# A change to a kernel

A Trainium2 kernel in raw Bass. Each change is traced through the code before it is run; then its result is given, and at the end why.

## The inputs

From the reference program:

~~~python
D_MODEL = 1024
BATCH = 1
SEQ = 256
DEPTH = 2
DEC_BATCH = 1
DEC_SEQ = 64
PAST_LEN = 512
CHUNK = 64
EPS = 1e-6
NEG_INF = -1e30
POOL_WINDOWS = (2, 4, 8, 16)
POOL_GROUPS = 4
POOL_GROUP_DIM = D_MODEL // 8
POOL_WIDTH = POOL_GROUPS * POOL_GROUP_DIM
POOL_HIST = 16 - 1
SWA_HEADS = 8
SWA_KV_HEADS = 2
SWA_HEAD_DIM = 64
SWA_GROUP = SWA_HEADS // SWA_KV_HEADS
SWA_WIDTH = SWA_HEADS * SWA_HEAD_DIM
SWA_KV_WIDTH = SWA_KV_HEADS * SWA_HEAD_DIM
WINDOW = 128
WINDOW_CHUNKS = WINDOW // CHUNK
BAND = WINDOW + CHUNK
NUM_BUCKETS = 32
MAX_DISTANCE = 128
MLA_HEADS = 8
MLA_NOPE_DIM = 64
MLA_ROPE_DIM = 32
MLA_QK_DIM = MLA_NOPE_DIM + MLA_ROPE_DIM
MLA_V_DIM = 64
MLA_Q_LORA = 384
MLA_KV_LORA = 256
MLA_WIDTH = MLA_HEADS * MLA_V_DIM
ROPE_THETA = 10000.0
Q_BLOCK = 128
N_BRANCH = 3
D_FF = -(-8 * D_MODEL // (3 * 256)) * 256
OFF_SWA_Q = POOL_WIDTH
OFF_SWA_K = OFF_SWA_Q + SWA_WIDTH
OFF_SWA_V = OFF_SWA_K + SWA_KV_WIDTH
OFF_MLA_Q = OFF_SWA_V + SWA_KV_WIDTH
~~~

The reference program's inputs, by name, type and shape:

~~~text
x_prompt: float32 [1, 256, 1024]
x_sample: float32 [1, 64, 1024]
cache_mla_latent: float32 [2, 1, 512, 256]
cache_mla_krope: float32 [2, 1, 512, 32]
cache_swa_k: float32 [2, 1, 128, 2, 64]
cache_swa_v: float32 [2, 1, 128, 2, 64]
state_pool: float32 [2, 1, 15, 512]
rel_bias: float32 [32, 8]
norm_mix: float32 [2, 1024]
w_in: float32 [2, 1024, 5024]
pool_w: float32 [2, 4, 128, 128]
pool_scale: float32 [2, 512]
swa_q_norm: float32 [2, 64]
swa_k_norm: float32 [2, 64]
swa_sink: float32 [2, 8]
mla_q_norm: float32 [2, 384]
mla_w_qup: float32 [2, 384, 768]
mla_kv_norm: float32 [2, 256]
mla_w_kvup: float32 [2, 256, 1024]
mla_qk_q_norm: float32 [2, 96]
mla_qk_k_norm: float32 [2, 96]
w_branch_pool: float32 [2, 512, 1024]
w_branch_swa: float32 [2, 512, 1024]
w_branch_mla: float32 [2, 512, 1024]
w_out: float32 [2, 1024, 1024]
norm_ffn: float32 [2, 1024]
w_gate_up: float32 [2, 1024, 5632]
w_down: float32 [2, 2816, 1024]
~~~

## The kernel

This version passes the check below. Parts that the changes do not touch are left out, as marked.

~~~python
import math
from contextlib import ExitStack
import concourse.bass as bass
import numpy as np
from concourse import mybir
F32 = mybir.dt.float32
F32R = mybir.dt.float32r
ALU = mybir.AluOpType
ACT = mybir.ActivationFunctionType
AX = mybir.AxisListType
ds = bass.ds
DEPTH, D, SEQ, DEC, PAST = 2, 1024, 256, 64, 512
T = SEQ + DEC
# ... lines 14 to 17 left out
CHUNK, WINDOW, BAND = 64, 128, 192
MH, QK, NOPE, ROPE = 8, 96, 64, 32
ROWS = NOPE + 2 * ROPE
# ... lines 21 to 24 left out
POOLS = (2, 4, 8, 16)
# ... lines 26 to 37 left out
NT = 131
QT = 6
ITEMS, SW_ITEMS = 9, 5
# ... lines 41 to 51 left out
def item_tile(i):
    return T_ATT + (4 + 3 * i if i < SW_ITEMS else BR_GATES + SW_ITEMS + 6 * (i - SW_ITEMS) + 5)
N_KV, N_Q, N_SWK, NNORM = 0, 1, 2, 3
NSTAT = NNORM + 2
C_MIX, C_FFN, C_PS, C_SWQ, C_SWK, C_MQ, C_MKV, C_GQ, C_GK, C_SINK, NPAR = 0, 8, 16, 20, 21, 22, 25, 27, 28, 29, 33
S_COR, S_EPS, S_OWN, NCS = 384, 448, 450, 452
K_ONES, K_BLK, K_ID, K_TAB, K_COR, K_EPS, K_ROW, K_NEG, NCST = 0, 128, 256, 384, 704, 768, 770, 898, 962
TABLE = ((0, 0, 64, 32), (0, 32, 64, 32), (0, 96, 64, 32), (1, 32, 96, 32),
# ... lines 60 to 72 left out
SWA = [(0, 64, 0, 0, None), (0, 128, 0, 0, None), (0, 192, 0, 1, 0), (64, 192, 1, 2, 1), (256, 192, 3, 4, 2)]
class Signals:
    def __init__(self, sem):
# ... lines 76 to 96 left out
        self.high_ready = sem("high_ready")
        self.split_ready = sem("split_ready")
        self.tile_full = sem("tile_full")
# ... lines 100 to 130 left out
        self.sq_mq = sem("sq_mq")
        self.mq_stat = sem("mq_stat")
# ... lines 133 to 147 left out
        self.own_parts = sem("own_parts")
        self.own_ready = sem("own_ready")
        self.kn_zero = sem("kn_zero")
        self.q_plain = sem("q_plain")
        self.q_sine = sem("q_sine")
        self.q_pair = sem("q_pair")
# ... lines 154 to 159 stand in the diff
        self.p_norm = sem("p_norm")
        self.pt_full = sem("pt_full")
        self.pt_copied = sem("pt_copied")
        self.pt_copied_act = sem("pt_copied_act")
        self.yp_high = sem("yp_high")
        self.ya_high = sem("ya_high")
# ... lines 166 to 184 left out
def trunk(nc, w_all, x_in, par_in, cst_in, rb_in, oh_in, lat_in, kr_in, swk_in, swv_in, hist_in,
          y_out, lat_out, kr_out, k_out, v_out, pool_out, scratch):
    base = [(nc.sbuf_base + 63) // 64 * 64]
    def at(name, shape, dt, offset):
        return nc.alloc_sbuf_tensor_at(name, shape, dt, offset=offset)
# ... lines 190 to 223 left out
    Kt = sb("Kt", [ROWS, MH, NKEY])
    V = sb("V", [128, 7, 512])
    rQ = base[0]
    Q = sb("Q", [ROWS, MH, T])
    rz = base[0]
# ... lines 229 to 231 left out
    base[0] = rz + 10240
    Kn = at("Kn", [128, 2, MH, ROWS], F32, rz)
    sqn = at("sqn", [128, 2, 512], F32, rz + 2 * MH * ROWS * 4)
    Vs = sb("Vs", [128, 5, 128])
    kT = sb("kT", [128, 448])
    qsr = at("qsr", [128, 4, T], F32, rQ)
    kvr = at("kvr", [128, 2, T], F32, rQ)
# ... lines 239 to 244 stand in the diff
    msum = at("msum", [128, 2, T], F32, r1 + (2 * KC + 2) * T * 4)
    gm = at("gm", [128, 2, T], F32, r1 + (2 * KC + 4) * T * 4)
    actH = at("actH", [128, FC, T], F32R, r1)
    actL = at("actL", [128, FC, T], F32R, r1 + FC * T * 4)
    r2 = base[0]
    G = sb("G", [128, 16, T])
    yAH = sb("yAH", [128, 8, T], F32R)
    yAL = sb("yAL", [128, 8, T], F32R)
    Ps = sb("Ps", [128, 4, BAND])
    PTs = sb("PTs", [128, 512])
    o = r2
# ... lines 256 to 276 left out
    o += NKEY * 4
    stdk = at("stdk", [128, 2, T], F32, o + 2 * KP * 4)
    sqm = at("sqm", [128, 4, T], F32, o)
    krn = at("krn", [128, KB, ROPE], F32, o)
    krs = at("krs", [128, KB, ROPE], F32, o + KB * ROPE * 4)
    ssq = at("ssq", [128, KB, MH], F32, o + 2 * KB * ROPE * 4)
    rk = at("rk", [128, KB, MH], F32, o + 2 * KB * ROPE * 4 + KB * MH * 4)
# ... lines 284 to 289 stand in the diff
    fab = at("fab", [128, 2, T], F32, r2 + 6 * T * 4)
    fp = at("fp", [128, 2, T], F32, r2 + 8 * T * 4)
    rb = at("rb", [32, 8], F32, rQ + 7 * T * 4)
    onehot = at("onehot", [32, 256], F32, rQ + 7 * T * 4 + 64)
    psum = nc.alloc_psum_tensor("psum", [128, 8, 512], F32)
    s = Signals(nc.alloc_semaphore)
    raw_ready = [nc.alloc_semaphore(f"raw_ready{i}") for i in range(RING)]
# ... lines 297 to 306 left out
    def col(c, l, rows=slice(0, 128), n=1):
        return par[rows, ds(l * NPAR + c, n)]
    ones = cst[:, K_ONES:K_ONES + 128]
    blk = cst[:, K_BLK:K_BLK + 128]
    ident = cst[:, K_ID:K_ID + 128]
    own = cst[:, S_OWN:S_OWN + 2]
# ... lines 313 to 378 left out
    def _(sp):
# ... lines 380 to 398 left out
        for i in range(1, EARLY):
            for q in range(RING):
# ... lines 401 to 405 left out
                if 4 <= n < 12:
                    table, row, at_row, rows = TABLE[n - 4]
                    sp.dma_start((cos, sin)[table][row:row + rows, :],
                                 cst_in[at_row:at_row + rows, K_TAB:K_TAB + T]).then_inc(s.tab_in, 16)
# ... lines 410 to 442 left out
    def _(pe):
        mm = nc.tensor.matmul
# ... lines 445 to 514 left out
        def rope_columns(l):
# ... lines 516 to 520 left out
            last.then_inc(s.tile_full, 1)
        def key_rows(l, kb):
# ... lines 523 to 529 left out
            elif kb == CACHED:
                pe.wait_ge(s.tile_free, l * NT + T_QL + 2)
# ... lines 532 to 545 left out
        def value_rows(l, kb):
# ... lines 547 to 551 left out
            elif kb == CACHED:
                pe.wait_ge(s.tile_free, l * NT + T_QL + 3)
# ... lines 554 to 565 left out
        def turn_keys(l, kb):
            pe.wait_ge(s.kn_rope, l * KB + kb + 1)
            pe.wait_ge(s.kn_ready, l * KB + kb + 1)
            for h in range(MH):
# ... lines 570 to 574 left out
                rows = fresh(kb)
# ... lines 576 to 579 left out
        def scores(l, i, part=0):
# ... lines 581 to 586 left out
            if i == SW_ITEMS and part == 0:
                pe.wait_ge(s.tile_free, l * NT + T_Q + MH)
                pe.wait_ge(s.q_pair, 4 * l + 4)
            if i < 5:
                k0, nk, _, _, _ = SWA[i]
                for tp in range(2):
                    for h in range(2):
                        for kv in range(2):
                            rows, half = slice(kv * 64, kv * 64 + 64), slice(h * 64, h * 64 + 64)
                            last = mm(psum[half, kv, tp * BAND:tp * BAND + nk], qw[rows, tp, i, half],
                                      kT[rows, k0:k0 + nk], start=True, stop=True)
                last.then_inc(s.s_full, 1)
                return
            def sample():
                for j in range(2):
                    for hq in range(2):
                        h = 2 * (i - 5) + hq
                        last = mm(psum[hq * 64:hq * 64 + 64, 2 + j, 0:SK], Q[:, h, SEQ:T],
                                  Kt[:, h, SEQ + j * SK:SEQ + (j + 1) * SK], start=True, stop=True)
                return last
            def prompt():
                for b, (bank, c0, _) in enumerate(PCHUNK):
                    nk = (b + 1) * CHUNK
                    for hq in range(2):
                        h = 2 * (i - 5) + hq
                        last = mm(psum[hq * 64:hq * 64 + 64, bank, c0:c0 + nk], Q[:, h, b * CHUNK:b * CHUNK + CHUNK],
                                  Kt[:, h, 0:nk], start=True, stop=True)
                return last
            if i == SW_ITEMS:
# ... lines 616 to 623 left out
        def turn(l, i):
            if i == 0:
                pe.wait_ge(s.mq_root, l + 1)
            pe.wait_ge(s.p_norm, l * ITEMS + i + 1)
            tr = nc.tensor.transpose
            if i < 5:
# ... lines 630 to 636 stand in the diff
                        c = 2 * kv * BAND + 128
                        last = tr(psum[:, 3, kv * 128:kv * 128 + 128], flat[:, c:c + 128], ident)
            else:
                for b, c0 in enumerate(TURNED):
                    tr(psum[:, b // 3, b % 3 * 128:b % 3 * 128 + 128], Pm[:, c0:c0 + 128], ident)
                for kk in range(4):
                    last = tr(psum[:, 2, kk * 128:kk * 128 + 128], Pm[:, 128 + kk * 128:256 + kk * 128], ident)
            last.then_inc(s.pt_full, 1)
# ... lines 645 to 651 stand in the diff
            if i == SW_ITEMS - 1:
                pe.wait_ge(s.tile_free, l * NT + t - 2)
            if i < 5:
# ... lines 655 to 684 stand in the diff
                    mm(psum[rows[hq], b, 128:256], V[:, 1, cols[hq]], pt[:, 4:6, rows[hq]], start=False, stop=True)
                for kk in range(5):
                    for hq in range(2):
                        c = 768 + kk * 128 + hq * 64
                        p = PTm[:, c:c + 64] if kk < 4 else pt[:, 0, rows[hq]]
                        last = mm(psum[rows[hq], b, SEQ:T], V[:, (3, 4, 5, 6, 2)[kk], cols[hq]], p,
                                  start=kk == 0, stop=kk == 4)
            last.then_inc(s.tile_full, 1)
        def gate(l, g):
            if g == BR_GATES:
                pe.wait_ge(s.tile_free, l * NT + item_tile(SW_ITEMS - 1) + 1)
            dense(l, gate_unit(g), gate_tile(g))
        def branch(l, u, t, yh, yl, k0):
            pe.wait_ge(s.split_ready, l * NU + u + 1)
            for m2 in range(2):
                open_tile(l, t + m2)
                for k in range(4):
                    last = products(psum[:, tbank(t + m2), 0:T], u % RING, (4 * m2 + k) * 128, 128,
                                    yh[:, k0 + k, :], yl[:, k0 + k, :], k == 0, k == 3)
                last.then_inc(s.tile_full, 1)
        def ffn_pair(l, j, q0):
            for q in (q0, q0 + 1):
                t = T_FFN + q
                pe.wait_ge(s.tile_free, l * NT + j * 4 + (t - 3))
# ... lines 709 to 713 left out
                last.then_inc(s.tile_full, 1)
        pe.wait_ge(s.warm_zero, 1)
        for _ in range(WARM):
            mm(psum[:, tbank(3), 0:T], ssum[:, 0:128], ssum[:], start=True, stop=True)
        for l in range(DEPTH):
# ... lines 719 to 725 left out
            if l == 0:
                pe.wait_ge(s.rb_in, 32)
                mm(psum[0:8, 3, 256:512], rb[:], onehot[:], start=True, stop=True).then_inc(s.brel_mm, 1)
# ... lines 729 to 755 left out
            pe.wait_ge(s.tile_free, l * NT + T_SV + 1)
            pe.wait_ge(s.cache_v, 16 * l + 16)
            for half in range(2):
                t = T_TV + half
                open_tile(l, t)
                for e, c0 in enumerate((VBLK[0:3], VBLK[3:5])[half]):
                    last = nc.tensor.transpose(psum[:, tbank(t), e * 128:e * 128 + 128], vT[:, c0:c0 + 128], ident)
                last.then_inc(s.tile_full, 1)
            pe.wait_ge(s.std_ready, l * NSTAT + NSTAT - 1)
            for tp in range(2):
                pe.wait_ge(s.sq_swq, 4 * l + 2 * tp + 2)
                for i in range(SW_ITEMS):
                    c = 32 + 4 * i + tp
                    for h in range(2):
                        half = slice(h * 64, h * 64 + 64)
                        last = mm(psum[half, 3, c:c + 3:2], sqw[:, tp, i, half], blk[:, 0:65:64], start=True, stop=True)
                last.then_inc(s.swq_stat, 1)
            pe.wait_ge(s.split_ready, l * NU + U_PW + 1)
            for g in range(4):
# ... lines 775 to 777 left out
                products(psum[:, tbank(t), 0:T], U_PW % RING, g * 128, 128, dH[:, g, :], dL[:, g, :], True, True) \
                    .then_inc(s.tile_full, 1)
            pe.wait_ge(s.cq_ready, 3 * l + 3)
            for q in range(QT):
                t = T_Q + q
                open_tile(l, t)
                pe.wait_ge(s.split_ready, l * NU + U_QUP + q // 2 + 1)
                for c in range(3):
                    e = 8 * (q // 2) + 3 * (q % 2) + c
                    last = products(psum[:, tbank(t), 0:T], (U_QUP + e // 8) % RING, (e % 8) * 128, 128,
                                    cqH[:, c, :], cqL[:, c, :], c == 0, c == 2)
                last.then_inc(s.tile_full, 1 if q < QT - 1 else MH - QT + 1)
            if l == 0:
# ... lines 791 to 804 stand in the diff
                gate(l, 3 + 2 * i)
                turn(l, i)
                scores(l, i + 1)
                values(l, i)
            for j in range(4):
                i = SW_ITEMS + j
                scores(l, i, part=1)
# ... lines 812 to 816 left out
            for r in range(4):
# ... lines 818 to 820 left out
                if r == 0:
                    pe.wait_ge(s.tile_free, l * NT + item_tile(ITEMS - 1) + 1)
# ... lines 823 to 832 left out
            pe.wait_ge(s.tile_free, l * NT + T_FFN - 2)
            two_dense(l, U_FFN, (tbank(T_FFN), tbank(T_FFN + 1)), AH, AL, s.h_ready, 16 * l + 8, s.tile_full,
# ... lines 835 to 839 left out
            for half in range(2):
                if half == 1:
                    pe.wait_ge(s.tile_free, l * NT + NT)
# ... lines 843 to 857 left out
    def _(act):
        A = nc.scalar.activation
        def high(l, u):
# ... lines 861 to 865 left out
            if U_QUP <= u < U_QUP + 3:
                for out, src in qup_pieces(u, raw, WH):
                    ins = nc.scalar.copy(out, src)
                ins.then_inc(s.high_ready, 1)
                return
            nc.scalar.copy(home(u)[0], raw[:, u % RING, :]).then_inc(s.high_ready, 2 if u == U_QL else 1)
        def rope_half(l):
            act.wait_ge(s.tile_full, l * NT + T_KR + 1)
            nc.scalar.copy(krt[64:128, 1, :], psum[0:64, tbank(T_KR), 0:T]).then_inc(s.kr_half, 1)
# ... lines 875 to 881 left out
        def cached_high(l, part):
            keys = (slice(T, T + 128), slice(T + 128, NKEY))[part]
            act.wait_ge(s.cache_lat[part], 16 * l + 16)
            nc.scalar.copy(ckvH[:, :, keys], ckv[:, :, keys]).then_inc(s.ckv_cache_high, 1)
        def norm_chunk(l, which, k, high=True, square=True):
            if high:
                act.wait_ge(s.x_ready, 16 * l + 8 * which + k + 1)
                A(AH[:, k, :], X[:, k, :], ACT.Copy, scale=col((C_MIX, C_FFN)[which] + k, l)).then_inc(s.h_high, 1)
            if square:
                if k >= 4:
                    act.wait_ge(s.sq_used, 16 * l + 8 * which + k - 3)
                A(SQ[:, k % 4, :], X[:, k, :], ACT.Square).then_inc(s.sq_ready, 1)
        def window_query(l, t):
            act.wait_ge(s.tile_free, l * NT + T_SQ + t + 1)
# ... lines 896 to 899 left out
        def root(l, n, rows, width, count, e=eps):
# ... lines 901 to 906 left out
            A(stdk[0:rows, n % 2, 0:width], psum[0:rows, sbank(idx), 0:width], ACT.Sqrt, scale=1.0 / count,
              bias=e[0:rows]).then_inc(s.std_ready, 1)
        def rope_rows(l, part):
# ... lines 910 to 912 left out
            nc.scalar.copy(krn[:, b0:b1, :], src).then_inc(s.kr_rows, 1)
            A(krs[:, b0:b1, :], src, ACT.Square).then_inc(s.kr_square, 1)
        def key_square(l, kb):
# ... lines 916 to 918 left out
            A(sqn[:, kb % 2, :], psum[:, kbank(kb), :], ACT.Square).then_inc(s.k_square, 1)
        def value_copy(l, kb):
            rows = fresh(kb)
            act.wait_ge(s.v_full, l * KB + kb + 1)
            nc.scalar.copy(V[rows, VSLOT[kb], :], psum[rows, kbank(kb) + 1, :]).then_inc(s.v_ready, 1)
        def key_root(l, kb):
# ... lines 925 to 927 left out
            A(rk[:, kb, :], ssq[:, kb, :], ACT.Sqrt, scale=1.0 / QK, bias=krm[:, 1, kb:kb + 1]).then_inc(s.k_std, 1)
        def key_columns(l, kb):
# ... lines 930 to 933 left out
            A(Kt[:, 0:4, KEY0[kb] + r0:KEY0[kb] + 128],
              psum[:, 0, :].rearrange("p (h n) -> p h n", h=4)[:, :, r0:128], ACT.Copy,
              scale=kgain[:]).then_inc(s.kt_act, 1)
        def query_pair(l, n):
            if n % 2:
                act.wait_ge(s.tile_free, l * NT + T_Q + n // 2 + 1)
            else:
                act.wait_ge(s.q_turned, 2 * l + n // 2 + 1)
            nc.scalar.copy(Q[NOPE:ROWS, 2 * n + 1, :], Q[NOPE:ROWS, 2 * n, :]).then_inc(s.q_pair, 1)
        def root_stream(l, which):
            idx = 0 if which == 0 else NSTAT - 1
            act.wait_ge(s.stat_full, l * NSTAT + idx + 1)
            A(stdk[:, 0, 0:T], psum[:, sbank(idx), 0:T], ACT.Sqrt, scale=1.0 / D, bias=eps).then_inc(s.std_ready, 1)
        def gate_tanh(l, g):
            act.wait_ge(s.tile_free, l * NT + gate_tile(g) + 1)
            A(G[:, g, :], G[:, g, :], ACT.Tanh, scale=0.5).then_inc(s.gate_ready, 1)
        def softmax_exp(l, i):
            act.wait_ge(s.s_sub, l * ITEMS + i + 1)
            if i < 5:
                nk = SWA[i][1]
                A(small[:, 12:16], small[:, 8:12], ACT.Exp)
                for t in range(4):
                    ins = A(Ps[:, t, 0:nk], Ps[:, t, 0:nk], ACT.Exp, bias=small[:, 4 + t:5 + t],
                            accum_out=small[:, 16 + t:17 + t])
                ins.then_inc(s.p_ready, 1)
                return
            c = 5 * (i - SW_ITEMS)
            for k, (b, c0, p0) in enumerate(PCHUNK):
                n = (k + 1) * CHUNK
                A(Pm[:, p0:p0 + n], psum[:, b, c0:c0 + n], ACT.Exp, scale=rq[:, c + k:c + k + 1],
                  bias=small[:, 24 + k:25 + k], accum_out=small[:, 8 + k:9 + k])
# ... lines 965 to 973 stand in the diff
            nc.scalar.copy(PTm[:, 768:1280], psum[:, 2, :]).then_inc(s.pt_copied_act, 1)
        def branch_high(l, i):
            act.wait_ge(s.tile_full, l * NT + item_tile(i) + 1)
            if i < 5:
                for tp in range(2):
                    ins = nc.scalar.copy(yAH[:, 2 * tp:2 * tp + 2, i * 64:i * 64 + 64], window_out(i, tp))
                ins.then_inc(s.ya_high, 1)
                return
            nc.scalar.copy(yAH[:, i - 1, :], psum[:, tbank(item_tile(i)), 0:T]).then_inc(s.ya_high, 1)
        def ffn_high(l, j, f_off):
            act.wait_ge(s.fp_ready, l * FC + j * 2 + (f_off + 1))
            A(actH[:, ds(j * 2 + f_off, 1), :].rearrange("p a n -> p (a n)"), fp[:, f_off % 2, :], ACT.Copy,
              scale=0.5).then_inc(s.act_high, 1)
        def ffn_pair(l, j, p, first=False):
            for q in (2 * p, 2 * p + 1):
# ... lines 989 to 991 left out
                else:
                    u = U_FFN + q + LEAD
                    act.wait_ge(raw_ready[u % RING], (l * (NU // RING) + j + (u // RING + 1)) * 16)
                    act.wait_ge(s.tile_full, l * NT + j * 4 + (T_FFN + q))
                    nc.scalar.copy(WH[:, u % RING, :], raw[:, u % RING, :]).then_inc(s.high_ready, 1)
                if q == 2 * p:
                    if not (first and p == 0):
                        ffn_high(l, j, p - 1)
                    act.wait_ge(s.tile_free, l * NT + j * 4 + (T_FFN + 2 * p + 1))
                    A(fth[:, p, :], fa[:, p, :], ACT.Tanh, scale=0.5).then_inc(s.th_ready, 1)
        act.wait_ge(s.warm_zero, 1)
        A(small[:, 31:32], ssum[:, 0:1], ACT.Sqrt)
# ... lines 1004 to 1009 left out
        for l in range(DEPTH):
# ... lines 1011 to 1061 left out
            act.wait_ge(s.tile_free, l * NT + T_KV + 2)
            A(SQ[:, 0:2, :], kvr[:], ACT.Square).then_inc(s.sq_kv, 1)
# ... lines 1064 to 1066 left out
            nc.scalar.copy(ckvH[:, 0, 0:T], ckv[:, 0, 0:T]).then_inc(s.ckv_high, 1)
            act.wait_ge(s.ckv_second, l + 1)
            nc.scalar.copy(ckvH[:, 1, 0:T], ckv[:, 1, 0:T]).then_inc(s.ckv_high, 1)
# ... lines 1070 to 1074 left out
            for kb in range(CACHED, KB):
# ... lines 1076 to 1080 left out
                else:
                    act.wait_ge(s.tile_free, l * NT + T_QL + 3)
                    A(SQ[:, 0:3, :], qlr[:], ACT.Square).then_inc(s.sq_q, 1)
# ... lines 1084 to 1089 left out
            for q in range(10):
# ... lines 1091 to 1093 left out
                if q == 5:
                    act.wait_ge(s.tile_free, l * NT + T_POOL + 4)
# ... lines 1096 to 1098 left out
                    act.wait_ge(s.tile_free, l * NT + T_SK + 1)
                    A(SQ[:, 3, 0:SEQ], kT[:, 0:SEQ], ACT.Square)
                    A(SQ[:, 3, SEQ:T], kT[:, 384:448], ACT.Square).then_inc(s.sq_swk, 1)
# ... lines 1102 to 1110 left out
                if q == 1:
                    act.wait_ge(s.stat_applied, l * NNORM + N_Q + 1)
                    nc.scalar.copy(cqH[:], qlr[:]).then_inc(s.cq_high, 1)
                if 4 <= q < 8:
                    act.wait_ge(s.d_ready, 4 * l + q - 3)
                    nc.scalar.copy(dH[:, q - 4, :], tR[:, (q - 4) % 3, :]).then_inc(s.d_high, 1)
# ... lines 1117 to 1119 left out
            A(rw[:], psum[:, 3, 32:52], ACT.Sqrt, scale=1.0, bias=eps64).then_inc(s.swq_root, 1)
            for g in range(4):
                act.wait_ge(s.tile_full, l * NT + T_PY + g + 1)
                A(yPH[:, g, :], psum[:, tbank(T_PY + g), 0:T], ACT.Copy, scale=col(C_PS + g, l)).then_inc(s.yp_high, 1)
# ... lines 1124 to 1126 left out
            for n in range(4):
                t = T_Q + (1, 3, 4, 5)[n]
                act.wait_ge(s.tile_full, l * NT + t + 1)
                for e in range(2):
                    ins = nc.scalar.copy(Q[0:NOPE, 2 * n + e, :], psum[64 * e:64 * e + 64, tbank(t), 0:T])
                ins.then_inc(s.q_plain, 1)
# ... lines 1133 to 1137 left out
            for g in range(2):
                if g > 0:
                    high(l, U_GATE + g + LEAD)
                act.wait_ge(s.q_plain, 4 * l + 4)
                if g == 0:
                    act.wait_ge(s.stat_applied, l * NNORM + N_SWK + 1)
                else:
                    query_pair(l, 2)
# ... lines 1146 to 1154 stand in the diff
            act.wait_ge(s.cache_k, 16 * l + 16)
# ... lines 1156 to 1162 stand in the diff
            softmax_exp(l, 0)
            for i in range(SW_ITEMS):
                high(l, gate_unit(2 + 2 * i) + LEAD)
                if i > 0:
                    gate_tanh(l, 2 * i)
                    gate_tanh(l, 2 * i + 1)
                high(l, gate_unit(3 + 2 * i) + LEAD)
                turned(l, i)
                if i + 1 < SW_ITEMS:
                    softmax_exp(l, i + 1)
                branch_high(l, i)
            for j in range(4):
                i = SW_ITEMS + j
# ... lines 1176 to 1185 left out
            for r in range(4):
# ... lines 1187 to 1189 left out
                for q in range(2):
                    act.wait_ge(s.tile_free, l * NT + t0 + q + 1)
                    A(gm[:, q, :], gm[:, q, :], ACT.Tanh, scale=0.5).then_inc(s.gate_ready, 1)
                high(l, u0 + 2 + LEAD)
                for q in range(2):
                    m = 2 * r + q
                    act.wait_ge(s.msum_ready, 8 * l + m + 1)
                    A(BH[:, m, :], msum[:, q, :], ACT.Copy, scale=0.5).then_inc(s.m_high, 1)
# ... lines 1198 to 1222 left out
    def _(dve):
        v = nc.vector
        TT, STT = v.tensor_tensor, v.scalar_tensor_tensor
        step = [0]
        def link(l, ins):
            ins.then_inc(s.dve_step, 1)
            step[0] += 1
            dve.wait_ge(s.dve_step, l * DVE_STEPS + step[0])
        def low(l, u):
            wh, wl = home(u)
            dve.wait_ge(s.high_ready, l * NU + u + 1)
            if u == U_QUP:
                for (out, src), (high, _) in zip(qup_pieces(u, raw, WL), qup_pieces(u, raw, WH)):
                    ins = TT(out, src, high.bitcast(F32), ALU.subtract)
                ins.then_inc(s.split_ready, 1)
# ... lines 1238 to 1243 left out
        def full_tile(l, t):
            dve.wait_ge(s.tile_full, l * NT + t + 1)
            return psum[:, tbank(t), :]
        def scaled(l, t, out):
            p = full_tile(l, t)
            TT(out, p[:, 0:T], rstd[:], ALU.mult).then_inc(s.tile_free, 1)
        def norm_low(l, which, k):
            dve.wait_ge(s.h_high, 16 * l + 8 * which + k + 1)
            STT(AL[:, k, :], X[:, k, :], col((C_MIX, C_FFN)[which] + k, l), AH[:, k, :].bitcast(F32),
                ALU.mult, ALU.subtract).then_inc(s.h_ready, 1)
# ... lines 1254 to 1262 left out
        def rope_mean(l, part):
# ... lines 1264 to 1267 left out
            v.tensor_scalar(krm[:, 1, b], krm[:, 0, b], 1.0 / QK, EPS, ALU.mult, ALU.add).then_inc(s.kr_mean, 1)
        def key_scale(l, kb):
# ... lines 1270 to 1280 left out
            TT(Kn[:, kb % 2, :, 0:NOPE], psum[:, kbank(kb), :].rearrange("p (h d) -> p h d", h=MH),
               rk[:, kb, :, None].to_broadcast([128, MH, NOPE]), ALU.mult).then_inc(s.kn_ready, 1)
        def key_columns(l, kb):
# ... lines 1284 to 1287 left out
            v.tensor_scalar(Kt[:, 4:8, KEY0[kb] + r0:KEY0[kb] + 128],
                            psum[:, 1, :].rearrange("p (h n) -> p h n", h=4)[:, :, r0:128],
                            kgain[:], None, ALU.mult).then_inc(s.kt_dve, 1)
# ... lines 1291 to 1294 left out
        def branch_low(l, i):
            t = item_tile(i)
            dve.wait_ge(s.ya_high, l * ITEMS + i + 1)
            if i < 5:
                for tp in range(2):
                    yh, yl = (y[:, 2 * tp:2 * tp + 2, i * 64:i * 64 + 64] for y in (yAH, yAL))
                    ins = TT(yl, window_out(i, tp), yh.bitcast(F32), ALU.subtract)
            else:
                ins = TT(yAL[:, i - 1, :], psum[:, tbank(t), 0:T], yAH[:, i - 1, :].bitcast(F32), ALU.subtract)
            ins.then_inc(s.tile_free, 1)
        def gate_out(l, g):
            p = full_tile(l, gate_tile(g))
            TT(G[:, g, :], p[:, 0:T], rstd[:], ALU.mult).then_inc(s.tile_free, 1)
        def softmax_start(l, i):
            dve.wait_ge(s.s_full, l * ITEMS + i + 1)
            if i < 5:
                nk = SWA[i][1]
                sink = sink2[:]
                P = Ps[:, :, 0:nk]
                for t in range(4):
                    ins = STT(Ps[:, t, 0:nk], psum[:, t // 2, (t % 2) * BAND:(t % 2) * BAND + nk],
                              rw[:, 4 * i + t:4 * i + t + 1], bias[:, t, BAND - nk:BAND], ALU.mult, ALU.add)
                link(l, ins)
                link(l, v.tensor_reduce(small[:, 0:4], P, AX.X, ALU.max))
                link(l, TT(small[:, 24:28], small[:, 0:4], sink, ALU.max))
                v.tensor_scalar(small[:, 4:8], small[:, 24:28], -1.0, None, ALU.mult)
                TT(small[:, 8:12], sink, small[:, 24:28], ALU.subtract).then_inc(s.s_sub, 1)
                return
            if i == SW_ITEMS:
# ... lines 1324 to 1327 left out
            c = 5 * (i - SW_ITEMS)
            STT(small[:, 24:29], small[:, 0:5], -1.0, rq[:, c:c + 5], ALU.mult, ALU.mult).then_inc(s.s_sub, 1)
        def softmax_end(l, i):
            dve.wait_ge(s.p_ready, l * ITEMS + i + 1)
            if i < 5:
                nk = SWA[i][1]
                P = Ps[:, :, 0:nk]
                if nk < 128:
                    v.memset(Ps[:, :, nk:128], 0.0)
                link(l, TT(small[:, 20:24], small[:, 16:20], small[:, 12:16], ALU.add))
                link(l, v.reciprocal(small[:, 20:24], small[:, 20:24]))
                TT(P, P, small[:, 20:24, None].to_broadcast([128, 4, nk]), ALU.mult).then_inc(s.p_norm, 1)
                return
            link(l, v.reciprocal(small[:, 16:21], small[:, 8:13]))
            for k, (p0, n) in enumerate(((0, 64), (640, 128), (768, 192), (1024, 256), (64, 576))):
                ins = v.tensor_scalar(Pm[:, p0:p0 + n], Pm[:, p0:p0 + n], small[:, 16 + k:17 + k], None, ALU.mult)
# ... lines 1344 to 1350 stand in the diff
            ins.then_inc(s.pt_copied, 1)
        def branch_out(l, b, m):
            p = full_tile(l, branch_tile(b, m))
            dve.wait_ge(s.gate_ready, 24 * l + 8 * b + m + 1)
            G_ = G[:, 8 * b + m, :]
            STT(G_, G_, 1.0, p[:, 0:T], ALU.add, ALU.mult).then_inc(s.tile_free, 1)
        def query_rope(l, r):
            if r == 1:
                dve.wait_ge(s.tile_free, l * NT + T_Q + 1)
            p = full_tile(l, T_Q + 2 * r)
            for c in range(4):
                src, dst = (slice(32 * b, 32 * b + 32) for b in (c, c ^ 1))
                ins = TT(ssum[dst], p[src, 0:T], sin[src], ALU.mult)
            ins.then_inc(s.q_sine, 1)
            dve.wait_ge(s.q_sine, 2 * l + r + 1)
            link(l, TT(p[:, 0:T], p[:, 0:T], cos, ALU.mult))
            for c in range(2):
                half = slice(64 * c, 64 * c + 64)
                ins = TT(Q[NOPE:ROWS, 4 * r + 2 * c, :], p[half, 0:T], ssum[half], ALU.add)
                ins.then_inc(s.tile_free if c else s.q_turned, 1)
        def ffn_product(l, j, f_off):
# ... lines 1372 to 1374 left out
            STT(fp[:, p, :], fth[:, p, :], 1.0, fab[:, p, :], ALU.add, ALU.mult).then_inc(s.fp_ready, 1)
        def ffn_low(l, j, f_off):
            dve.wait_ge(s.fp_ready, l * FC + j * 2 + (f_off + 1))
            dve.wait_ge(s.act_high, l * FC + j * 2 + (f_off + 1))
            STT(actL[:, ds(j * 2 + f_off, 1), :].rearrange("p a n -> p (a n)"), fp[:, f_off % 2, :], 0.5,
                actH[:, ds(j * 2 + f_off, 1), :].rearrange("p a n -> p (a n)").bitcast(F32),
                ALU.mult, ALU.subtract).then_inc(s.act_ready, 1)
        def ffn_pair(l, j, p, first=False):
# ... lines 1383 to 1385 left out
            for q, out in ((2 * p, fa), (2 * p + 1, fb)):
# ... lines 1387 to 1392 left out
                dve.wait_ge(s.tile_full, l * NT + j * 4 + (T_FFN + q + 1))
                TT(out[:, p, :], psum[:, tbank(T_FFN + q), 0:T], rstd[:], ALU.mult).then_inc(s.tile_free, 1)
# ... lines 1395 to 1402 left out
        for l in range(DEPTH):
# ... lines 1404 to 1406 left out
            for kb in range(CACHED):
                key_scale(l, kb)
                if kb == 0:
                    dve.wait_ge(s.gains_in, 32)
                    TT(kgain[QK:ROWS], gains[QK:ROWS, l, 1:2], gains[QK:ROWS, l, 0:1], ALU.mult).then_inc(s.gains, 1)
# ... lines 1412 to 1430 left out
            TT(WF[:], raw[:, U_KR % RING, :].rearrange("p (k c) -> p k c", k=KC)[:, :, 0:64],
               col(C_MIX, l, n=KC)[:, :, None].to_broadcast([128, KC, 64]), ALU.mult).then_inc(s.split_ready, 1)
# ... lines 1433 to 1442 left out
            dve.wait_ge(s.tile_free, l * NT + T_KR + 1)
# ... lines 1444 to 1448 left out
            STT(ckv[:, 0, 0:T], kvr[:, 0, :], col(C_MKV, l), r, ALU.mult, ALU.mult).then_inc(s.stat_applied, 1)
            STT(ckv[:, 1, 0:T], kvr[:, 1, :], col(C_MKV + 1, l), r, ALU.mult, ALU.mult).then_inc(s.ckv_second, 1)
            scaled(l, T_QL, qlr[:, 0, :])
            for c in range(2):
                dve.wait_ge(s.ckv_high, 2 * l + c + 1)
                ins = TT(ckvL[:, c, 0:T], ckv[:, c, 0:T], ckvH[:, c, 0:T].bitcast(F32), ALU.subtract)
            ins.then_inc(s.ckv_ready, 1)
# ... lines 1456 to 1462 left out
            for q in range(10):
# ... lines 1464 to 1477 left out
                if q == 0:
                    key_columns(l, KB - 1)
                    r = recip(l, N_Q, 128, T)
                    for c in range(3):
                        ins = STT(qlr[:, c, :], qlr[:, c, :], col(C_MQ + c, l), r, ALU.mult, ALU.mult)
# ... lines 1483 to 1486 left out
                if 3 <= q < 7:
# ... lines 1488 to 1492 left out
                    for a, b, n in ((HIST, 0, SEQ), (2 * HIST + SEQ, SEQ, DEC)):
                        ins = STT(tR[:, g % 3, b:b + n], ws[:, a:a + n], 1.0 / POOLS[g], full[:, g, a:a + n],
# ... lines 1495 to 1540 left out
            for h in range(2):
                for kv in range(2):
                    ins = v.tensor_copy(sink2[h * 64:h * 64 + 64, 2 * kv:2 * kv + 2],
# ... lines 1544 to 1573 left out
            for r in range(4):
# ... lines 1575 to 1581 left out
                for q in range(2):
                    p = full_tile(l, t0 + 2 + q)
                    dve.wait_ge(s.gate_ready, 24 * l + 16 + 2 * r + q + 1)
                    STT(mt[:, q, :], gm[:, q, :], 1.0, p[:, 0:T], ALU.add, ALU.mult).then_inc(s.tile_free, 1)
# ... lines 1586 to 1615 left out
    def _(pool):
        g_ = nc.gpsimd
        step = [0]
        def link(l, ins):
            ins.then_inc(s.pool_step, 1)
            step[0] += 1
            pool.wait_ge(s.pool_step, l * POOL_STEPS + step[0])
        def sum_squares(l, which, k0=1, k1=KC):
            c = 16 * l + 8 * which
            for k in range(k0, k1):
                pool.wait_ge(s.sq_ready, c + k + 1)
                if k == 1:
                    g_.tensor_tensor(ssum[:], SQ[:, 0, :], SQ[:, 1, :], ALU.add).then_inc(s.sq_used, 2)
                else:
                    pool.wait_ge(s.sq_used, c + k)
                    g_.tensor_tensor(ssum[:], ssum[:], SQ[:, k % 4, :], ALU.add).then_inc(s.sq_used, 1)
        def low(l, u):
            pool.wait_ge(s.high_ready, l * NU + u + 1)
            if U_QUP <= u < U_QUP + 3:
                for (out, src), (high, _) in zip(qup_pieces(u, raw, WL), qup_pieces(u, raw, WH)):
                    ins = g_.tensor_tensor(out, src, high.bitcast(F32), ALU.subtract)
                ins.then_inc(s.split_ready, 1)
# ... lines 1638 to 1640 left out
        def ab(l, j, p):
            pool.wait_ge(s.tile_free, l * NT + j * 4 + (T_FFN + 2 * p + 2))
            g_.tensor_tensor(fab[:, p, :], fa[:, p, :], fb[:, p, :], ALU.mult).then_inc(s.ab_ready, 1)
        def sum_query_squares(l):
            pool.wait_ge(s.sq_q, l + 1)
            link(l, g_.tensor_tensor(SQ[:, 0, :], SQ[:, 0, :], SQ[:, 1, :], ALU.add))
            g_.tensor_tensor(SQ[:, 0, :], SQ[:, 0, :], SQ[:, 2, :], ALU.add).then_inc(s.q_sum, 1)
        def rope_keys(l, kb):
# ... lines 1649 to 1655 left out
            for a, at_heads in enumerate((slice(4, 16, 11), slice(6, 14, 7))):
                ins = g_.tensor_tensor(groups[:, :, at_heads, :],
                                       krn[:, kb:kb + 1, None, a * 16:a * 16 + 16].to_broadcast([128, MH // 2, 2, 16]),
                                       scale[:, :, :, None].to_broadcast([128, MH // 2, 2, 16]), ALU.mult)
            ins.then_inc(s.kn_rope, 1)
        for l in range(DEPTH):
# ... lines 1662 to 1664 left out
            g_.memset(Kn[:, :, :, NOPE:ROWS], 0.0).then_inc(s.kn_zero, 1)
# ... lines 1666 to 1676 left out
            g_.tensor_tensor(SQ[:, 0, :], SQ[:, 0, :], SQ[:, 1, :], ALU.add).then_inc(s.kv_sum, 1)
# ... lines 1678 to 1685 left out
            g_.memset(full[:, :, 0:HIST], 0.0).then_inc(s.hist_zero, 1)
# ... lines 1687 to 1689 left out
            for g in range(4):
                pool.wait_ge(s.tile_free, l * NT + T_POOL + g + 1)
# ... lines 1692 to 1696 left out
                for e in range(g + 1):
                    d = 1 << e
                    lo = (1 << (e + 1)) - 1
                    out = (wsum, wsum2)[g % 2][:, e % 2, :]
                    link(l, g_.tensor_tensor(out[:, lo:FULLW], src[:, lo:FULLW], src[:, lo - d:FULLW - d], ALU.add))
                    src = out
                g_.tensor_tensor(src[:, HIST:HIST + 16], src[:, HIST:HIST + 16], cor[:, g, :], ALU.mult) \
                    .then_inc(s.win_ready, 1)
# ... lines 1705 to 1710 stand in the diff
                for m in (2 * j, 2 * j + 1):
                    pool.wait_ge(s.tile_free, l * NT + branch_tile(1, m) + 1)
                    g_.tensor_tensor(G[:, m, :], G[:, m, :], G[:, 8 + m, :], ALU.add).then_inc(s.gsum_ready, 1)
            for m in range(KC):
                pool.wait_ge(s.tile_free, l * NT + T_MERGE + 4 * (m // 2) + 2 + m % 2 + 1)
                pool.wait_ge(s.gsum_ready, 8 * l + m + 1)
                if m >= 2:
                    pool.wait_ge(s.m_ready, 8 * l + m - 1)
                g_.tensor_tensor(msum[:, m % 2, :], mt[:, m % 2, :], G[:, m, :], ALU.add).then_inc(s.msum_ready, 1)
# ... lines 1720 to 1728 left out
def kernel(x_prompt, x_sample, cache_mla_latent, cache_mla_krope, cache_swa_k, cache_swa_v,
# ... lines 1730 to 1777 left out
    def cols(g):
# ... lines 1779 to 1847 left out
~~~

## The check

Each version is built for the chip and then run in the instruction-level simulator with its race detector on. The run must end, and the outputs must be finite and agree with the reference within bounds. A version can fail by a data race, a semaphore race, a deadlock, NaN or inf, wrong values, a read of memory that it has not written, or a refusal by the build. The simulator fills memory that was never written with NaN and refuses most reads of bytes that still belong to an earlier tile.

## Change 1, to the kernel above

~~~diff
--- before.py
+++ after.py
@@ -154,6 +154,7 @@
         self.q_turned = sem("q_turned")
         self.hist_zero = sem("hist_zero")
         self.pad_rows = sem("pad_rows")
+        self.own_rows = sem("own_rows")
         self.s_full = sem("s_full")
         self.s_sub = sem("s_sub")
         self.p_ready = sem("p_ready")
@@ -239,6 +240,7 @@
     qlr = at("qlr", [128, 3, T], F32, rQ + 4 * T * 4)
     Pm = at("Pm", [128, 1280], F32, rz)
     PTm = at("PTm", [128, 1280], F32, rz + 1408 * 4)
+    Vz = at("Vz", [128, 512], F32, rz + (1408 + 1280) * 4)
     BH = at("BH", [128, KC, T], F32R, r1)
     BL = at("BL", [128, KC, T], F32R, r1 + KC * T * 4)
     mt = at("mt", [128, 2, T], F32, r1 + 2 * KC * T * 4)
@@ -284,6 +286,7 @@
     krm = at("krm", [128, 2, KB], F32, o + 2 * KB * ROPE * 4 + 2 * KB * MH * 4)
     o += 2 * KP * 4 + 2 * T * 4
     assert o <= nc.sbuf_usable_end and base[0] <= nc.sbuf_usable_end, (o, base[0], nc.sbuf_usable_end)
+    sqm2 = at("sqm2", [128, 4, T], F32, r2 + 2 * T * 4)
     fa = at("fa", [128, 2, T], F32, r2)
     fb = at("fb", [128, 2, T], F32, r2 + 2 * T * 4)
     fth = at("fth", [128, 2, T], F32, r2 + 4 * T * 4)
@@ -630,7 +633,8 @@
                 second = SWA[i][4]
                 for t in range(4):
                     k0 = 64 if second is not None and t % 2 else 0
-                    last = tr(psum[:, 2, t * 128:t * 128 + 128], Ps[:, t, k0:k0 + 128], ident)
+                    bank, c = (2 + t // 2, t % 2) if second is None else (2, t)
+                    last = tr(psum[:, bank, c * 128:c * 128 + 128], Ps[:, t, k0:k0 + 128], ident)
                 if second is not None:
                     flat = Ps[:].rearrange("p t k -> p (t k)")
                     for kv in range(2):
@@ -645,7 +649,6 @@
         def values(l, i):
             t = item_tile(i)
             open_tile(l, t)
-            pe.wait_ge(s.pt_copied, l * ITEMS + i + 1)
             b = tbank(t)
             if i == 0:
                 pe.wait_ge(s.tile_free, l * NT + T_TV + 2)
@@ -655,30 +658,35 @@
                 first, second = SWA[i][2:4], SWA[i][4]
                 dims = [slice(kv * 64, kv * 64 + 64) for kv in range(2)]
                 if second is None:
+                    pe.wait_ge(s.pt_copied_act, l * ITEMS + i + 1)
+                    pe.wait_ge(s.pt_copied, l * ITEMS + i + 1)
                     for kv in range(2):
                         last = mm(psum[dims[kv], b, 0:256], Vs[:, first[0], dims[kv]], PTs[:, kv * 256:kv * 256 + 256],
                                   start=True, stop=True)
                 else:
-                    pe.wait_ge(s.pt_copied_act, 7 * l + i - 1)
+                    pe.wait_ge(s.pt_copied_act, l * ITEMS + i + 1)
                     for tp in range(2):
                         rows = slice(tp * 64, tp * 64 + 64)
                         for kv in range(2):
                             mm(psum[dims[kv], (even_bank(i), b)[tp], 0:128], V2[rows, second, dims[kv]],
                                P2[rows, kv * 128:kv * 128 + 128], start=True, stop=False)
+                    pe.wait_ge(s.pt_copied, l * ITEMS + i + 1)
                     for tp in range(2):
                         for kv in range(2):
                             c = (2 * kv + tp) * 128
                             last = mm(psum[dims[kv], (even_bank(i), b)[tp], 0:128], Vs[:, first[tp], dims[kv]],
                                       PTs[:, c:c + 128], start=False, stop=True)
             else:
-                pe.wait_ge(s.pt_copied_act, 7 * l + i - 1)
+                pe.wait_ge(s.pt_copied_act, l * ITEMS + i + 1)
+                pe.wait_ge(s.pt_copied, l * ITEMS + i + 1)
                 if i == SW_ITEMS:
                     pe.wait_ge(s.pad_rows, l + 1)
+                    pe.wait_ge(s.own_rows, 2 * l + 2)
                 rows = [slice(0, 64), slice(64, 128)]
                 cols = [slice((2 * (i - 5) + hq) * 64, (2 * (i - 5) + hq) * 64 + 64) for hq in range(2)]
                 pt = PTm[:, 0:768].rearrange("k (c q) -> k c q", c=6)
                 for hq in range(2):
-                    mm(psum[rows[hq], b, 0:64], V[0:64, 0, cols[hq]], pt[0:64, 0, rows[hq]], start=True, stop=True)
+                    mm(psum[rows[hq], b, 0:64], Vz[:, cols[hq]], pt[:, 0, rows[hq]], start=True, stop=True)
                 for hq in range(2):
                     mm(psum[rows[hq], b, 64:256], V[:, 0, cols[hq]], pt[:, 1:4, rows[hq]], start=True, stop=False)
                 for hq in range(2):
@@ -791,14 +799,15 @@
                 pe.wait_ge(s.own_ready, 1)
             for g in range(2):
                 gate(l, g)
-                for h in range(4 * g, 4 * g + 4, 2):
-                    pe.wait_ge(s.sq_mq, 8 * l + h + 2)
-                    for b in range(5):
-                        c = 5 * (h // 2) + b
-                        for hq in range(2):
-                            last = mm(psum[hq * 64:hq * 64 + 64, 3, c:c + 1], sqm[:, (h + hq) % 4, b * 64:b * 64 + 64],
-                                      own[:, hq:hq + 1], start=True, stop=True)
-                    last.then_inc(s.mq_stat, 2)
+            for h in range(0, MH, 2):
+                pe.wait_ge(s.sq_mq, 8 * l + h + 2)
+                sq = (sqm, sqm2)[h // 4]
+                for b in range(5):
+                    c = 5 * (h // 2) + b
+                    for hq in range(2):
+                        last = mm(psum[hq * 64:hq * 64 + 64, 3, c:c + 1], sq[:, (h + hq) % 4, b * 64:b * 64 + 64],
+                                  own[:, hq:hq + 1], start=True, stop=True)
+            last.then_inc(s.mq_stat, 1)
             scores(l, 0)
             for i in range(SW_ITEMS):
                 gate(l, 2 + 2 * i)
@@ -965,9 +974,10 @@
             A(Pm[:, 64:640].rearrange("p (a n) -> p a n", a=2), psum[:, 2:4, 0:SK], ACT.Exp, scale=rq[:, c + 4:c + 5],
               bias=small[:, 28:29], accum_out=small[:, 12:13]).then_inc(s.p_ready, 1)
         def turned(l, i):
+            act.wait_ge(s.pt_full, l * ITEMS + i + 1)
             if i < 2:
+                nc.scalar.copy(PTs[:, 256:512], psum[:, 3, 0:256]).then_inc(s.pt_copied_act, 1)
                 return
-            act.wait_ge(s.pt_full, l * ITEMS + i + 1)
             if i < SW_ITEMS:
                 nc.scalar.copy(P2[:], psum[:, 3, 0:256]).then_inc(s.pt_copied_act, 1)
                 return
@@ -1146,9 +1156,7 @@
                     query_pair(l, 3)
                 for h in range(4 * g, 4 * g + 4):
                     act.wait_ge(s.q_pair, 4 * l + 2 * g + 2)
-                    if h >= 4:
-                        act.wait_ge(s.mq_stat, 8 * l + h - 3)
-                    A(sqm[:, h % 4, :], Q[:, h, :], ACT.Square).then_inc(s.sq_mq, 1)
+                    A((sqm, sqm2)[g][:, h % 4, :], Q[:, h, :], ACT.Square).then_inc(s.sq_mq, 1)
                 if g == 0:
                     high(l, U_GATE + g + LEAD)
             act.wait_ge(s.stat_applied, l * NNORM + N_SWK + 1)
@@ -1156,7 +1164,7 @@
             for e, c0 in ((0, 128), (1, 320)):
                 act.dma_start(k_out[ds(l * 2 + e, 1)].rearrange("a p n -> (a p) n"),
                               kT[:, c0:c0 + WINDOW]).then_inc(s.out_k, 16)
-            act.wait_ge(s.mq_stat, 8 * l + 8)
+            act.wait_ge(s.mq_stat, l + 1)
             A(rq[:], psum[:, 3, 0:20], ACT.Sqrt, scale=1.0 / QK, bias=eps).then_inc(s.mq_root, 1)
             gate_tanh(l, 0)
             gate_tanh(l, 1)
@@ -1344,7 +1352,9 @@
             ins.then_inc(s.p_norm, 1)
         def turned(l, i):
             dve.wait_ge(s.pt_full, l * ITEMS + i + 1)
-            if i < 5:
+            if i < 2:
+                ins = v.tensor_copy(PTs[:, 0:256], psum[:, 2, 0:256])
+            elif i < 5:
                 ins = v.tensor_copy(PTs[:], psum[:, 2, :])
             else:
                 ins = v.tensor_copy(PTm[:, 0:768].rearrange("p (a n) -> p a n", a=2), psum[:, 0:2, 0:384])
@@ -1705,6 +1715,9 @@
             pool.wait_ge(s.split_ready, l * NU + U_PW + LEAD - 1)
             for u in range(U_PW - 1, gate_unit(BR_GATES)):
                 low(l, u + LEAD)
+            pool.wait_ge(s.tile_full, l * NT + item_tile(SW_ITEMS - 1) + 1)
+            g_.memset(Vz[64:128, :], 0.0).then_inc(s.own_rows, 1)
+            g_.tensor_copy(Vz[0:64, :], V[0:64, 0, :]).then_inc(s.own_rows, 1)
             for j in range(4):
                 for u in range(3):
                     low(l, gate_unit(BR_GATES + j) + u + LEAD)
~~~

### Trace

1. The hunks, in order.
- New semaphore `own_rows`.
- New `Vz` [128, 512] fp32 at `rz + (1408 + 1280) * 4`.
- New `sqm2` [128, 4, T] at `r2 + 2 * T * 4`.
- PE `turn`: items 0 and 1 transpose into banks 2 and 3, columns 0:256.
- PE `values`: the `pt_copied` wait moves into the branches; `pt_copied_act` target becomes `l * ITEMS + i + 1`; new wait `own_rows >= 2 * l + 2`; the first MLA matmul reads `Vz` with 128 rows.
- PE statistics: all eight heads after both gates, one `mq_stat` increment per layer, bank 3 columns 0:20.
- ACT `turned`: waits `pt_full` for every item; for i < 2 copies bank 3 into `PTs[:, 256:512]`.
- ACT squares: g = 1 writes `sqm2`; the `mq_stat` wait goes; the root waits `l + 1`.
- DVE `turned`: for i < 2 copies only `psum[:, 2, 0:256]`.
- POOL: waits `tile_full`, zeroes `Vz[64:128]`, copies `V[0:64, 0, :]` into `Vz[0:64]`.

2. Where does `Vz` lie? `PTm` starts at rz + 1408·4 = rz + 5632 and spans 1280·4 = 5120 bytes, so it ends at rz + 10752. `Vz` starts at (1408 + 1280)·4 = 10752 and spans 2048 bytes: rz + 10752 to rz + 12800. It clears `Pm`, `PTm`, `Kn` (2·8·128·4 = 8192 bytes, ROWS = 64 + 64 = 128) and `sqn` (8192 to 12288, an early phase).

3. What is allocated there? `base[0] = rz + 10240`, then `Vs = sb("Vs", [128, 5, 128])` takes 2560 bytes, rz + 10240 to 12800, and `kT` follows at 12800. The body of `sb` is left out; all sizes are multiples of 64. So `Vz` covers slots 1 to 4 of `Vs` exactly and stops at `kT`, which the `k_out` DMA reads. The constant agrees with `PTm` ending in `Vs` slot 0. `Vz` is an alias of `Vs[:, 1:5, :]`.

4. Are the `Vs` reads finished before POOL writes `Vz`? The last printed readers are the `values` matmuls, `Vs[:, first[tp], dims[kv]]`, with first = (3, 4) for i = 4. POOL waits `tile_full >= l * NT + item_tile(SW_ITEMS - 1) + 1`, raised by `last.then_inc(s.tile_full, 1)` at the end of `values(l, 4)`. The Trainium skill, "TensorE: Matmul & The Clock Gate", states that matmuls end in program order, so the wait covers all five window items. The definition of `V2`, the copies that fill `Vs`, and any `v_out` DMA are left out.

5. `own_rows`. Two increments per layer: 2 after layer 0, 4 after layer 1. PE waits 2 and 4, the full counts. Layer 1's increments follow a wait on `values(1, 4)`, which comes after the layer-0 wait in PE's stream. The Trainium skill, "GPSIMD Engine Reference", warns that consecutive POOL instructions do not order the cores; here the memset writes partitions 64:128 and the copy 0:64, disjoint, each with its own increment. Both operands are SBUF. The source `V[0:64, 0, :]` is written by `value_copy` on ACT; ACT later raises `pt_copied_act` for item 4, PE waits on it, and POOL waits on PE's `tile_full`. The chain holds.

6. Can the new POOL wait block what PE needs? It stands after the `low` calls up to `gate_unit(BR_GATES) - 1 + LEAD`. In the window loop PE runs gates 2 to 11 before `values(l, 4)`. `G[:, 8 * b + m]` with 16 entries and the `j` loop over `BR_GATES + j` put gates 0 to 11 below `BR_GATES`; the constant itself is left out. `scores(l, 5)` precedes `values(l, 4)` and waits on `tile_free` and `q_pair`, not on POOL's later work. PE's `own_rows` wait is in `values(l, 5)`, after the increment POOL needs. No cycle appears.

7. The `Vz` matmul. `Vz[:, cols[hq]]` is [128, 64] and `pt[:, 0, rows[hq]]` is [128, 64]. Rows 64:128 of `pt[:, 0]` meet zeros, so they must be finite. They are the transpose of a `Pm` block copied by DVE over all partitions, and the sample matmul reads them with kk = 4 as softmax weights. Zero times a finite weight leaves the old sum.

8. `sqm2`. r2 + 2560 to r2 + 2560 + 5120 = 7680; each `G` slot is 1280 bytes, so it aliases `G[:, 2:6]`. Gates 0 and 1 stay outside. Does `gate_out(l, 2)` overwrite it too early? It waits `tile_full` of gate tile 2, and PE issues `gate(l, 2)` after the statistics matmuls and `scores(l, 0)`; in-order completion closes it. Earlier users: in layer 1 the previous FFN's `fb`, `fth`, `fab`, long drained through the residual stream. The aliases at `o = r2` in lines 256 to 276 are left out.

9. `sq_mq` and `mq_stat`. ACT raises 8 per layer; PE waits 2, 4, 6, 8 (10 to 16 in layer 1). h = 4 reads `sqm2[:, 0]` and `[:, 1]`, written for g = 1, h % 4 = 0, 1. The removed wait guarded reuse of `sqm` slots inside a layer; each slot now has one write per layer. ACT waits 1, then 2, against one increment per layer. PE now runs `gate(l, 1)` before any `sq_mq` wait; ACT raises `high` for those units without waiting on `mq_stat`. Bank 3 is read by ACT only after the last statistics matmul.

10. `pt_copied_act`. Now one increment for each of 9 items: i = 0 gives 1, i = 2 gives 3, i = 8 gives 9, layer 1 starts at 10. The targets `9 * l + i + 1` match. `pt_copied` stays 9 per layer.

11. Bank 3 for items 0 and 1. t = 0, 1 go to bank 2, t = 2, 3 to bank 3 at columns 0:128 and 128:256. ACT's root reads bank 3 columns 0:20; `turn(l, 0)` opens with `pe.wait_ge(s.mq_root, l + 1)`. The `rw` root precedes it, through `p_norm`. DVE reads bank 2 and ACT bank 3, so the collision rule of the Trainium skill, "PSUM — Partial Sum Buffer", is met. `scores(l, 1)` writes banks 0 and 1 only. `turn(l, 1)` follows `values(l, 0)`, which waits on both copies. Layout: `PTs[:, 256:512]` holds t = 2, 3, the kv = 1 half that `values` reads.

12. Overwrite of `PTs[:, 256:512]` by ACT. It waits `pt_full` of item i, raised after `values(l, i - 1)` read `PTs`. For i = 2 DVE rewrites the whole of `PTs` after `pt_full` = 3, behind `values(l, 1)`, which waited for ACT's copy.

13. The moved `pt_copied` wait, items 2 to 4. The first matmuls read only `P2` and `V2` and write `even_bank(i)` and `b` while DVE may still read bank 2. If `even_bank(i)` were 2 this would collide. `even_bank` and `tbank` are left out. `scores(l, 5)`, which may touch banks 2 and 3, is not moved by the diff. For MLA items both waits still precede every matmul.

14. Weighing. All changed counts agree, bank use is separated by printed waits, and no cycle was found. The riskiest new accesses are POOL's writes to `Vz` over `Vs[:, 1:5]`, closed by `pool.wait_ge(s.tile_full, l * NT + item_tile(SW_ITEMS - 1) + 1)`, and ACT's writes to `sqm2` over `G[:, 2:6]`, closed on the later side by PE order. A race with an omitted alias of either region, or with `even_bank`, remains possible but is not shown. The version is expected to pass.

Verdict before the run: it passes the check (chance of passing: 66 in 100).

### Result

The version failed with a data race.

~~~text
RaceCondition: Serialization hazard (Pool instruction with Q7 core 4 writing SBUF partitions 64-79 then Pool instruction with Q7 core 0 writing SBUF partitions 64-79): the earlier instruction is Pool instruction #75 and engine Pool is only synchronized with Pool instructions through #72 when the current instruction issues; two Q7 cores both reading, or both writing, the same 16 SBUF partitions at the same time can corrupt data and hang the Pool engine (seen on trn2 hardware). Make the Pool engine wait for the earlier instruction's completion before it issues the current one.
Earlier instruction:
I-9954 :  PL TensorTensor wait:S[high_ready]>=37 out=[dt.float32r@WL_55_set:[[4096, 128], [1, 1024]]] in=[dt.float32@raw_52_set:[[4096, 128], [1, 1024]], dt.float32@WH_53_set:[[4096, 128], [1, 1024]]] op=AluOpType.subtract  update:S[split_ready]++1
Current instruction:
I-9956 :  PL Memset wait:S[tile_full]>=47 out=[dt.float32@Vz_89_set+32768:[[512, 64], [1, 512]]] mode=Const constant=0  update:S[own_rows]++1
~~~

## Trying a fix

The message names Pool instruction #75, I-9954, the `low` subtract into WL over 128 partitions, and the current I-9956, the change's `g_.memset(Vz[64:128, :], 0.0)`. Q7 cores are counted from an operand's start partition. The subtract starts at 0, so core 4 writes partitions 64-79; the memset starts at 64, so core 0 writes them. Its wait, `tile_full` >= 47, orders PE work, while Pool is synchronized only through #72. Trace step 5 compared only the memset and the copy. The next `low` would likely meet the same mismatch from the other side. A repair can keep each core on its partitions: clearing all of `Vz` from partition 0 settles both neighbours, where a wait before the memset mends one. The copy then overwrites cleared rows, so it must wait for the memset.

~~~diff
--- before.py
+++ after.py
@@ -1717,5 +1717,6 @@
                 low(l, u + LEAD)
             pool.wait_ge(s.tile_full, l * NT + item_tile(SW_ITEMS - 1) + 1)
-            g_.memset(Vz[64:128, :], 0.0).then_inc(s.own_rows, 1)
+            g_.memset(Vz[:], 0.0).then_inc(s.own_rows, 1)
+            pool.wait_ge(s.own_rows, 2 * l + 1)
             g_.tensor_copy(Vz[0:64, :], V[0:64, 0, :]).then_inc(s.own_rows, 1)
             for j in range(4):
~~~

Memset and copy both start at partition 0, matching the full-width subtracts. The wait counts 1 in layer 0 and 3 in layer 1; the copy then raises 2 and 4, which PE awaits. The extra clear covers only rows the copy already wrote, behind the same `tile_full` wait, and `POOL_STEPS` stays untouched. The remaining risk is a hidden fault in an omitted alias of `sqm2` or `Vz`, or in `even_bank`. Passing is likelier than not. Chance of passing: 77 in 100.

The patched version passed the check.

The run confirms that the clear from partition 0 removes the reported hazard and shows no second fault; the patched version was not run on a chip. It cures the fault and keeps the whole change, giving up only the overlap of memset and copy. The statement before the run that the copy "must wait for the memset" is not shown: no run left the new wait out.

## Why change 1 failed

The deciding rule comes from the message: two Q7 cores must not both write, or both read, the same 16 partitions unsynchronized, here even in different tensors. It reports corruption and hangs seen on trn2. Before the change `low` needed no wait on this account, as far as the printed lines show: every Pool instruction whose operands are printed in full starts at partition 0 and so gives each core the same partitions. The body of `qup_pieces` and some Pool lines are left out.

The trace in hindsight. Step 5 went wrong: "the memset writes partitions 64:128 and the copy 0:64, disjoint, each with its own increment". It assumed that disjoint bytes suffice and that a partition range keeps its cores, and never looked at the Pool instruction before the memset. Step 6 visited the `low(l, u + LEAD)` calls, but for deadlock only. That the `low` after the copy meets the old memset the same way is likely, but was not run.

Step 2 is also false in saying `Vz` "clears" `sqn`: rz + 10752 to 12800 overlaps rz + 8192 to 12288 by 1536 bytes, so only time separates them. Step 8 is false in naming `fab` among the earlier users: `fab` starts at `r2 + 6 * T * 4` = r2 + 7680, where `sqm2` ends, so of the three only `fb` and `fth` overlap it. The trace named no second fault; the aliases and the moved `pt_copied` wait stand in the patched version, which passed.

To carry over. When a change adds or alters a GpSimd instruction so that an operand starts at another partition than those of the Pool instructions before and after it, check them: if both write (or both read) the same partitions through different cores, even in different tensors, a wait or an explicit drain must cover their completion, and a wait on another engine's semaphore may not reach the latest of them.
